# A change to a kernel

A Trainium2 kernel in raw Bass. Each change is traced through the code before it is run; then its result is given, and at the end why.

## The inputs

From the reference program:

~~~python
D_MODEL = 1024
BATCH = 1
SEQ = 256
DEPTH = 2
N_MEM = 256
RMS_EPS = 1e-6
N_SUBNORMS = 6
ML_HEADS = 4
ML_QK_DIM = D_MODEL // 2 // ML_HEADS
ML_V_DIM = D_MODEL // ML_HEADS
ML_CHUNK = 64
ML_GATE_CAP = 15.0
ML_IN_WIDTH = 2 * ML_HEADS * ML_QK_DIM + 2 * D_MODEL + 2 * ML_HEADS
SB_HEADS = 16
SB_HEAD_DIM = D_MODEL // SB_HEADS
SB_BLOCK = 128
XA_HEADS = 4
XA_HEAD_DIM = D_MODEL // XA_HEADS
D_FF = -(-8 * D_MODEL // (3 * 256)) * 256
N_ML_LAYERS = (DEPTH + 1) // 2
N_SB_LAYERS = DEPTH // 2
DEPTH_2 = 1
CHUNK = 64
Q_BLOCK = 128
EPS = 1e-6
HG_HEADS = 4
HG_DK = 128
HG_DV = 128
HG_WIDTH = HG_HEADS * HG_DK
FOX_HEADS = 8
FOX_DH = 64
FOX_WIDTH = FOX_HEADS * FOX_DH
MEM_HEADS = 4
MEM_DH = 128
MEM_WIDTH = MEM_HEADS * MEM_DH
N_BRANCH = 3
D_FF_2 = 2816
CONV_W = 3
IN_SPLITS = (HG_WIDTH, HG_WIDTH, HG_WIDTH, HG_WIDTH,
             FOX_WIDTH, FOX_WIDTH, FOX_WIDTH, FOX_HEADS,
             MEM_WIDTH, N_BRANCH * D_MODEL)
_drawn_inputs = setup_inputs
def setup_inputs(seed=0):
    out = dict(first_inputs(seed))
    for name, value in second_inputs(seed + 1).items():
        if name != "x":
            out[name + "_2"] = value
    return out
def setup_inputs(seed=0):
    import zlib
    import numpy as np
    out = dict(_drawn_inputs(seed))
    spreads = {}
    factors = {'ml_head_gain': 2.983,
     'mem_2': 2.677,
     'norm_mix_g_2': 8.0,
     'norm_mem_g_2': 8.0,
     'hgrn_lb_logits_2': 8.0,
     'hgrn_norm_g_2': 8.0,
     'fox_f_bias_2': 8.0,
     'fox_q_norm_g_2': 8.0,
     'fox_k_norm_g_2': 8.0,
     'mem_q_norm_g_2': 8.0,
     'mem_k_norm_g_2': 8.0,
     'norm_ffn_g_2': 8.0,
     'ffn_conv_b_2': 27.442}
    for name, (base, spread) in spreads.items():
        noise = np.random.default_rng([zlib.crc32(name.encode()), seed]).standard_normal(out[name].shape)
        drawn = base * np.exp(spread * noise) if base else spread * noise
        out[name] = __import__('jax').numpy.asarray(drawn.astype(out[name].dtype))
    for name, factor in factors.items():
        out[name] = (out[name] * factor).astype(out[name].dtype)
    return out
~~~

## The kernel

This version passes the check below. Parts that the changes do not touch are left out, as marked.

~~~python
from contextlib import ExitStack
import concourse.bass as bass
from concourse import mybir
ALU = mybir.AluOpType
ACT = mybir.ActivationFunctionType
AX = mybir.AxisListType
F32 = mybir.dt.float32
BF16 = mybir.dt.bfloat16
F32R = mybir.dt.float32r
U8 = mybir.dt.uint8
EPS = 1e-6
BIG = -1.0e30
D = 1024
NT = 2
FF = 2816
FT = FF // 128
NJ = FT // 2
# ... lines 18 to 31 stand in the diff
        1), ("am0", 1)),
        "ml_act": (("mlq1", 1), ("ml_ig", 1), ("ml_fg", 1), ("ml_lf", 1), ("mlk1", 1), ("ml_em", 1), ("lb_exp", 1)),
        "ml_dve": (("mlq0", 1), ("ml_b15", 1), ("ml_a", 1), ("ml_d", 1), ("ml_ng", 1), ("mlk0", 1), ("ml_acol", 1),
        ("lb_e", 1)),
        "m2_act": (("mk_act", 1), ("mv_act", 1), ("h_ln", 1), ("hi_act", 1), ("fq_act", 1), ("fk_act", 1), ("f_ln",
        1), ("h_A01", 1), ("fv_act", 1), ("mq_act", 1)),
        "m2_dve": (("mk_dve", 1), ("mv_dve", 1), ("h_k", 1), ("h_G", 1), ("hi_dve", 1), ("fq_dve", 1), ("fk_dve", 1),
        ("f_u", 1), ("f_min", 1), ("f_c", 1), ("f_ng", 1), ("fv_dve", 1), ("f_gq", 1), ("f_cc", 1), ("mq_dve", 1)),
        "heads_T": (("ya_T", 4), ("fqT_T", 4), ("fkT_T", 4), ("mkT_T", 4), ("mqT_T", 4)),
        "heads_a": (("fqT_a", 2), ("fkT_a", 2), ("mkT_a", 2), ("mqT_a", 2)),
        "heads_d": (("fqT_d", 2), ("fkT_d", 2), ("mkT_d", 2), ("mqT_d", 2)),
        "heads_n": (("fq_n", 2), ("fk_n", 2), ("mq_n", 2), ("mk_n", 2)),
}
class Piece:
    def __init__(self, n, of, raw, hi, lo):
        self.n, self.of, self.raw, self.hi, self.lo = n, of, raw, hi, lo
class Chunk:
    def __init__(self, n, src, view, pieces, tm_no, cut):
        self.n, self.src, self.view, self.pieces, self.tm_no, self.cut = n, src, view, pieces, tm_no, cut
        self.end = pieces[-1].n + 1
class Rows:
    def __init__(self, h, l, sem, need):
        self.h, self.l, self.sem, self.need, self.met = h, l, sem, need, 0
# ... lines 55 to 59 left out
def build_program(nc, I, out):
    ctx = ExitStack()
    with ctx:
        def sb(name, shape, dt=F32):
            return ctx.enter_context(nc.sbuf_tensor(name, shape, dt))
        ps = ctx.enter_context(nc.psum_tensor("ps", [128, 8, 512], F32))
# ... lines 66 to 70 left out
        RR = sb("RR", [128, 11264], F32R)
# ... lines 72 to 88 left out
        ar = sb("ar", [128, 13056])
        def reg(off, n):
            return ar[:, off:off + n]
        def rr(off, k):
            return RR[:, off:off + 256 * k].rearrange("p (k t) -> p k t", t=256)
        taken = [0]
        def stat(n):
            o = taken[0]
            taken[0] += n
            return st[:, o:o + n]
# ... lines 99 to 104 stand in the diff
        mem_n = [reg(5648, 2048).rearrange("p (t d) -> p t d", t=2), reg(6144, 2048).rearrange("p (t d) -> p t d", t=2)]
        def heads(x, n):
            return x.rearrange("p (h d) -> p h d", h=n)
        def two(x):
            return x.rearrange("p (a c) -> p a c", a=2)
        x2 = I["x"].rearrange("o (t p) d -> p (o t) d", p=128)
        m1 = I["mem"].rearrange("o (t p) d -> p (o t) d", p=128)
        m2 = I["mem_2"].rearrange("o (t p) d -> p (o t) d", p=128)
        o2 = out.rearrange("o (t p) d -> p (o t) d", p=128)
        def gain1(l, i):
# ... lines 115 to 119 left out
        C = {}
        order = []
        pieces = []
# ... lines 123 to 216 left out
        def end(name):
            return C[name].end
        S = {}
        for name in NAMES.split():
            S[name] = ctx.enter_context(nc.semaphore(name))
        before = {}
# ... lines 223 to 239 left out
        q3 = reg(0, 1024).rearrange("p (h t) -> p h t", h=4)
        k3 = reg(1024, 1024).rearrange("p (h t) -> p h t", h=4)
        V4 = reg(2048, 2064).rearrange("p (t h d) -> p t h d", t=2, h=4)
        DP = reg(4112, 1536).rearrange("p (h c) -> p h c", h=4)
        og = reg(5648, 2048).rearrange("p (t d) -> p t d", t=2)
        sq = reg(9488, 512)
        rows = reg(7696, 1792).rearrange("p (n t) -> p n t", t=256)
        ig, fg, spc, av, mv_, dv, ng = (rows[0:4, i, :] for i in range(7))
        xq = [reg(512 * i, 512).rearrange("p (k t) -> p k t", k=2) for i in range(3)]
        P_of = [[reg(b + 512 * i, 512).rearrange("p (t m) -> p t m", t=2) for i in range(3)] for b in (1536, 1536, 5120)]
# ... lines 250 to 255 stand in the diff
        Sp = [reg(6144 + 768 * i, 768).rearrange("p (h c) -> p h c", h=2) for i in range(3)]
        Aw = [reg(8448 + 768 * i, 768).rearrange("p (h c) -> p h c", h=2) for i in range(2)]
        Oh2 = [r[:, 0:2, :] for r in Hr] + [XTh[:, 6:8, :]]
        Ol2 = [r[:, 2:4, :] for r in Hr] + [XTl[:, 6:8, :]]
        mk = Vx[:, 0, :].rearrange("p (t d) -> p t d", t=2)
        mv = Vx[:, 1, :].rearrange("p (t d) -> p t d", t=2)
        hq, hf, hk, hG = (reg(1024 * i, 1024).rearrange("p (h t) -> p h t", h=4) for i in range(4))
        KQ = [reg(4096, 1024), reg(1024, 1024)]
        Am = reg(5120, 1024).rearrange("p (g t) -> p g t", g=8)
        A01 = reg(6144, 512).rearrange("p (h t) -> p h t", h=4)
        hi = reg(6656, 1024).rearrange("p (t d) -> p t d", t=2)
        hg = reg(7680, 1024).rearrange("p (t d) -> p t d", t=2)
        fq, fk, fv, mq = (reg(8704 + 1024 * i, 1024).rearrange("p (t d) -> p t d", t=2) for i in range(4))
        fl, fc = reg(12800, 256)[0:8, :], fcr[:, :]
# ... lines 270 to 272 left out
        sqa = [Kx[:, 4 * i:4 * i + 4, :].rearrange("p k t -> p (k t)") for i in range(2)] + [reg(7680, 1024), reg(5120, 1024)]
        hn_src = [(fq, 8), (fk, 8), (mq, 4), (mk, 4)]
        yah, yal, ybh, ybl, ych, ycl = (rr(4096 + 1024 * i, 4) for i in range(6))
        mkT = reg(3072, 1024).rearrange("p (k t) -> p k t", k=4)
# ... lines 277 to 279 left out
        PTf = reg(1536, 1536).rearrange("p (h c) -> p h c", h=4)
        mg = reg(8704, 2048).rearrange("p (t d) -> p t d", t=2)
        bt = reg(10752, 1024)
# ... lines 283 to 290 left out
        def tensor_program(pe):
            def fm(name, X, bank):
                for i, p in enumerate(C[name].pieces):
                    o = ps[:, bank, 256 * i:256 * i + 256]
                    pe.wait_ge(S["w_lo"], p.n + 1)
                    for k in range(8):
                        if X.met <= k:
                            pe.wait_ge(X.sem, X.need[k])
                            X.met = k + 1
                        pe.matmul(o, p.hi[:, k, :], X.h[:, k, :], start=k == 0, stop=False)
# ... lines 301 to 306 stand in the diff
                    r = slice(128 * t, 128 * t + 128)
                    if t and second:
                        pe.wait_ge(*at(*second))
                    for i, p in enumerate(C[name].pieces):
                        if not t:
                            pe.wait_ge(S["w_lo"], p.n + 1)
                        for k in range(2):
                            g = k0 + 2 * i + k
                            if X.met <= g:
                                pe.wait_ge(X.sem, X.need[g])
                                X.met = g + 1
                            pe.matmul(o, X.h[:, g, r], p.hi[:, k, :], start=g == 0, stop=False)
                            pe.matmul(o, X.h[:, g, r], p.lo[:, k, :], start=False, stop=False)
                            m = pe.matmul(o, X.l[:, g, r], p.hi[:, k, :], start=False, stop=g == K - 1)
                        if t:
                            m.then_inc(S["w_used"], 1)
                    if not t:
                        m.then_inc(S["tm_first"], 1)
            def gate_rows(name, X, bank, m, n):
                p, = C[name].pieces
                pe.wait_ge(S["w_lo"], p.n + 1)
# ... lines 328 to 333 left out
                t.then_inc(S["w_used"], 1)
            def turn(src, nk, sem, need, banks, done, own=False):
                for t in range(NT):
                    pe.wait_ge(*at(sem, need[t]))
# ... lines 338 to 354 left out
            def scores(l, h, q, k, nk):
# ... lines 356 to 360 left out
                m.then_inc(S["xs"], 1)
            def weights(l, h):
                pe.wait_ge(S["xp"], 4 * l + h + 1)
                if h:
                    pe.wait_ge(S["xt"], 4 * l + h)
# ... lines 366 to 369 left out
                s.then_inc(S["xw"], 1)
            def outputs(l, h, v, nk):
                pe.wait_ge(S["xt"], 4 * l + h + 1)
                if h:
                    pe.wait_ge(S["xo"], 4 * l + h)
# ... lines 375 to 379 left out
                s.then_inc(S["xv"], 1)
            def cross_attention(l, X, between):
                O = Rows(XTh, XTl, S["xo"], [4 * l + k // 2 + 1 for k in range(8)])
                for i in range(7):
                    if i < 4:
                        if i == 0:
                            pe.wait_ge(X.sem, X.need[2])
                        fm(f"xq{l}_{i}", X, i)
                    if 1 <= i < 5:
                        h = i - 1
                        if h < 2:
                            pe.wait_ge(S["K_act"], 2 * l + 2)
                            pe.wait_ge(S["K_dve"], 2 * l + 2)
                        else:
                            pe.wait_ge(S["xe"], 4 * l + h - 1)
                        pe.wait_ge(S["xq"], 4 * l + h + 1)
                        scores(l, h, xq[h % 3], Kx[:, 2 * h:2 * h + 2, :], 2)
                    if 2 <= i < 6:
                        if i == 2:
                            pe.wait_ge(S["V_dve"], 2 * l + 2)
                            if l:
                                pe.wait_ge(S["m_lo"], 16)
                        weights(l, i - 2)
                    if i >= 3:
                        if i == 3:
                            pe.wait_ge(S["V_act"], 2 * l + 2)
                        outputs(l, i - 3, Vx, 2)
                    if i in between:
                        between[i]()
                    if i in (4, 5):
                        out_chunk(f"xo{l}_", i - 4, O)
# ... lines 411 to 417 stand in the diff
                    pe.wait_ge(S["f_lo"], e)
                    h = Hr[j % 3]
                    pp = C[f"d{f}_{j}"].pieces
                    for i, t in ([(0, 0), (1, 0), (0, 1), (1, 1)] if last else [(0, 0), (0, 1), (1, 0), (1, 1)]):
                        p = pp[i]
                        if not t:
                            pe.wait_ge(S["w_lo"], p.n + 1)
                        r = slice(128 * t, 128 * t + 128)
                        for half in range(2):
                            o, c = ps[:, 2 * t + half, :], slice(512 * half, 512 * half + 512)
                            pe.matmul(o, h[:, i, r], p.hi[:, 0, c], start=j == 0 and i == 0, stop=False)
                            pe.matmul(o, h[:, i, r], p.lo[:, 0, c], start=False, stop=False)
                            m = pe.matmul(o, h[:, 2 + i, r], p.hi[:, 0, c], start=False, stop=last and i == 1)
                        if t:
                            m.then_inc(S["w_used"], 1)
# ... lines 433 to 444 stand in the diff
                down(NJ - 1)
            pe.wait_ge(S["g1_in"], 16)
            pe.wait_ge(*at("ident", 1))
            pe.transpose(ps[:, 6, 0:96], grows[0:96, 0, :], ident[0:96, 0:96]).then_inc(S["gains_T"], 1)
            X = norm_rows(0)
            pe.wait_ge(S["n_lo"], 3)
            fm("mlq0", X, 0)
            fm("mlq1", X, 1)
            gate_rows("mlg", X, 2, 4, 2)
            fm("mlk0", X, 3)
            pe.wait_ge(*at("mlq0", 1))
            fm("mlk1", X, 0)
# ... lines 457 to 464 left out
            m.then_inc(S["ml_cols"], 1)
# ... lines 466 to 468 left out
            for h in (1, 2, 3, 0):
# ... lines 470 to 476 left out
                pe.matmul(ps[:, b, 256:384], sel, ng[:, 128:256], start=False, stop=True,
                          skip_group_check=True).then_inc(S["ml_log"], 1)
            pe.wait_ge(S["ml_dec"], 4)
            pe.wait_ge(S["g2_in"], 13 * 16)
            pe.transpose(ps[:, 6, 0:53], grows[0:53, 1, :], ident[0:53, 0:53]).then_inc(S["gains_T"], 1)
            pe.wait_ge(S["gains"], 2)
# ... lines 483 to 486 left out
            pe.wait_ge(S["m_lo"], 4)
            for h in range(4):
                b = 4 + h
                pe.matmul(ps[:, b, 0:256], k3[:, h, 0:128], q3[:, h, :], start=True, stop=True)
                pe.matmul(ps[:, b, 256:384], k3[:, h, 128:256], q3[:, h, 128:256], start=True, stop=True).then_inc(S["ml_qk"], 1)
            pe.wait_ge(S["ml_p"], 4)
            mem_rows(0, 1)
            pe.wait_ge(S["mlv_act"], 1)
            tm("mlo0a", X, 0, 8, (1, 2), ("mlv_dve", 1))
            tm("mlo0b", X, 4, 8, (1, 2))
            pe.wait_ge(S["mlv_act"], 2)
# ... lines 498 to 500 left out
            pe.wait_ge(S["m_lo"], 8)
            pe.wait_ge(*at("v_ones", 1))
            for h in range(4):
                pe.matmul(ps[:, 4 + h, 0:257], DP[:, h, 0:128], V4[:, 0, h, 0:257], start=True, stop=True).then_inc(S["ml_num"], 1)
            pe.wait_ge(S["ml_og"], 4)
            keys(0, 0, 0, M)
            pe.wait_ge(S["ml_hs"], 1)
            for h in range(4):
                pe.matmul(ps[:, 4 + h, 0:257], DP[:, h, 128:256], V4[:, 0, h, 0:257], start=True, stop=False)
                pe.matmul(ps[:, 4 + h, 0:257], DP[:, h, 256:384], V4[:, 1, h, 0:257], start=False, stop=True).then_inc(S["ml_num"], 1)
            keys(0, 1, 1, M)
            pe.wait_ge(S["K_dve"], 1)
            keys(0, 2, 0, M)
            pe.wait_ge(S["ml_hs"], 2)
            values(0, 0, "a", M)
            pe.wait_ge(S["K_dve"], 2)
            pe.wait_ge(S["K_act"], 1)
            turn(xn, 8, "ml_z", (1, 2), (0, 1, 2, 3), "z_T")
            values(0, 0, "b", M)
            O = Rows(XTh, XTl, S["z_lo"], [k + 1 for k in range(8)])
            pe.wait_ge(S["z_lo"], 3)
            out_chunk("mlw", 0, O, ("z_lo", 7))
            out_chunk("mlw", 1, O, ("z_lo", 8))
            out_chunk("mlw", 2, O)
            out_chunk("mlw", 3, O)
            keys(0, 3, 5, M)
            pe.wait_ge(S["V_dve"], 1)
            pe.wait_ge(S["V_act"], 1)
            values(0, 1, "a", M)
            X = norm_rows(1)
            values(0, 1, "b", M)
            cross_attention(0, X, {})
            pe.wait_ge(S["xe"], 4)
            keys(1, 0, 4, M)
# ... lines 535 to 541 stand in the diff
            values(1, 0, "b", M)
            X = norm_rows(3)
            sb_O = Rows(Tiles([Hr[i // 2][:, i % 2, :] for i in range(6)] + [XTh[:, 6, :], XTh[:, 7, :]]),
                        Tiles([Hr[i // 2][:, 2 + i % 2, :] for i in range(6)] + [XTl[:, 6, :], XTl[:, 7, :]]),
                        S["sb_lo"], [k // 2 + 1 for k in range(8)])
            def sb_scores(p):
                for h in range(2):
                    o = ps[:, 4 + 2 * (p % 2) + h, :]
                    r = slice(64 * h, 64 * h + 64)
                    pe.matmul(o[:, 0:128], identb[:, :], mStr[:, :], start=True, stop=False, skip_group_check=True)
# ... lines 552 to 555 left out
                m.then_inc(S["sb_z"], 1)
            def sb_weights(p):
                pe.wait_ge(S["sb_sp"], p + 1)
# ... lines 559 to 564 left out
                m.then_inc(S["sb_w"], 1)
            def sb_values(p):
                c = 256 * (p % 2)
                pe.wait_ge(S["sb_a"], p + 1)
# ... lines 569 to 575 left out
                m.then_inc(S["sb_v"], 1)
            for i in range(10):
                if i == 0:
                    pe.wait_ge(X.sem, X.need[2])
# ... lines 580 to 582 left out
                    pe.wait_ge(S["V_dve"], 3)
                    pe.wait_ge(S["V_act"], 3)
# ... lines 585 to 589 left out
                if i == 2:
                    pe.wait_ge(S["sb_k"], 2)
                    fm("sbq2", X, 0)
                if i == 3:
                    pe.wait_ge(S["sbv_dve"], 1)
                    fm("sbk2", X, 1)
                    pe.wait_ge(S["sbv_act"], 1)
                    fm("sbq3", X, 2)
                if i == 4:
                    pe.wait_ge(S["sb_q"], 3)
                    tm("sbv1a", X, 0, 8, (0, 1), ("sb_k", 3))
                    tm("sbv1b", X, 4, 8, (0, 1))
                if i == 5:
                    pe.wait_ge(S["sb_q"], 4)
                    fm("sbk3", X, 2)
                if i == 6:
                    pe.wait_ge(S["sbv_act"], 2)
                    keys(1, 3, 1, M)
                if i == 7:
                    pe.wait_ge(S["sbv_dve"], 2)
                    out_chunk("sbo", 0, sb_O, ("sb_k", 4))
                if i < 8:
                    if i >= 2:
                        pe.wait_ge(S["sb_a"], i - 1)
                    if i % 2 == 0:
                        pe.wait_ge(S["sb_q"], i // 2 + 1)
                        pe.wait_ge(S["sb_k"], i // 2 + 1)
# ... lines 617 to 619 left out
                if i >= 2:
                    p = i - 2
                    if p % 4 == 0:
                        pe.wait_ge(S["sbv_dve"], p // 4 + 1)
                        pe.wait_ge(S["sbv_act"], p // 4 + 1)
                    if p >= 2 and p % 2 == 0:
                        pe.wait_ge(S["sb_lo"], p // 2)
                    sb_values(p)
            pe.wait_ge(S["K_act"], 4)
# ... lines 629 to 631 left out
            pe.wait_ge(S["g3_in"], 32)
            pe.transpose(ps[:, 4, 0:88], grows[0:88, 2, :], ident[0:88, 0:88]).then_inc(S["gains_T"], 1)
# ... lines 634 to 636 left out
            def mem2_half(part):
                if part == 0:
                    pe.wait_ge(S["V_dve"], 4)
                    pe.wait_ge(S["V_act"], 4)
                    pe.wait_ge(S["gains"], 3)
                else:
                    pe.wait_ge(S["m_lo"], 12)
# ... lines 644 to 655 left out
            pe.wait_ge(X.sem, X.need[2])
# ... lines 657 to 660 left out
            def level(j, i):
                n = 128 if i == 7 else 64
                b0 = 4 + 2 * (j % 2)
                if i == 7:
                    pe.wait_ge(*at("h_k", 1))
                    pe.wait_ge(S["h_q"], 2)
                    pair = [(k8[:, g, :], q8[:, g, :]) for g in range(8)]
                else:
                    pe.wait_ge(S["h_m1"], i + 1)
                    pe.wait_ge(S["h_m2"], i + 1)
# ... lines 671 to 673 left out
                    else:
                        pe.wait_ge(S["h_cp"], j - 1)
# ... lines 676 to 680 left out
                m.then_inc(S["h_A"], 1)
            pe.wait_ge(S["h_q"], 1)
# ... lines 683 to 795 left out
            for i in range(7):
                if i == 1:
                    pe.wait_ge(S["gate"], 3)
                    tm("gate3a", X, 0, 8, (0, 1), ("gate", 4))
                    tm("gate3b", X, 4, 8, (0, 1))
                if i == 2:
                    pe.wait_ge(S["gate"], 5)
                    tm("gate4a", X, 0, 8, (2, 3), ("gate", 6))
                    tm("gate4b", X, 4, 8, (2, 3))
                if i == 3:
                    pe.wait_ge(S["gate"], 7)
                    tm("gate5a", X, 0, 8, (0, 1), ("gate", 8))
                    tm("gate5b", X, 4, 8, (0, 1))
                if i == 4:
                    pe.wait_ge(S["gate"], 9)
                    tm("br00a", Ya, 0, 4, (2, 3), ("gate", 10))
                if i == 5:
                    pe.wait_ge(S["gate"], 11)
                    tm("br01a", Ya, 0, 4, (0, 1), ("gate", 12))
                if i == 6:
                    pe.wait_ge(S["mg0"], 1)
                    tm("br10a", Yb, 0, 4, (2, 3), ("mg0", 2))
                if 1 <= i < 5:
# ... lines 819 to 824 left out
                    if h >= 2:
                        pe.wait_ge(S["xe"], 8 + h - 1)
# ... lines 827 to 831 left out
            pe.wait_ge(S["mg0"], 4)
            tm("br20a", Yc, 0, 4, (1, 3), ("mt", 2))
            pe.wait_ge(S["mg0"], 3)
            tm("br11a", Yb, 0, 4, (0, 2), ("mt", 1))
            turn(mg[:, :, 0:512], 4, "mg", (3, 4), (4, 5, 6, 7), "mT_T", own=True)
            pe.wait_ge(S["mt"], 3)
            tm("br21a", Yc, 0, 4, (1, 3), ("mt", 4))
            Xm = Rows(XTh, XTl, S["mT_lo"], [k + 1 for k in range(8)])
            pe.wait_ge(S["mt"], 5)
            out_chunk("mo", 0, Xm, ("mt", 6))
            turn(mg[:, :, 512:1024], 4, "mg", (7, 8), (4, 5, 6, 7), "mT_T", own=True)
            pe.wait_ge(S["mt"], 7)
# ... lines 844 to 848 left out
        def scalar_program(act):
            made = [0]
            own = [0]
            def hi_to(n):
                while made[0] < min(n, len(pieces)):
# ... lines 854 to 856 left out
                    if p.n >= NSP:
                        act.wait_ge(S["w_used"], p.n - NSP + 1)
                    act.activation(p.hi, p.raw, ACT.Copy).then_inc(S["w_hi"], 1)
                    made[0] += 1
            def past(name):
                hi_to(end(name) + NSP)
            def step(i):
                own[0] += 1
                i.then_inc(S["act_step"], 1)
                return own[0]
            def squares(no):
                for t in range(NT):
                    if no == 0:
                        act.wait_ge(S[f"x_in{t}"], 16)
                    else:
                        act.wait_ge(S["resid"], 2 * no - 1 + t)
                    act.activation(xn[:, t, :], xr[:, t, :], ACT.Square, accum_out=n_st[no][t][0]).then_inc(S["n_sq"], 1)
            def mem_squares(i):
                for t in range(NT):
                    act.wait_ge(S[f"mem{i}_in{t}"], 16)
                    act.activation(mem_n[i][:, t, :], mem_tm[:, t, :], ACT.Square, accum_out=m_st[i][t][0]).then_inc(S["m_sq"], 1)
            def norm_hi(no, g):
                for k in range(8):
                    b, half = half_bank(k, (0, 1, 2, 3))
                    act.wait_ge(S["n_T"], 8 * no + k + (1 if half else 3))
                    if half:
                        act.wait_ge(S["n_lo"], 8 * no + k - 1)
                    act.activation(XTh[:, k, :], ps[:, b, 256 * half:256 * half + 256], ACT.Copy,
                                   scale=g[:, k:k + 1]).then_inc(S["n_hi"], 1)
            def mem_hi(i, part, g):
                for k in range(4):
                    b, half = half_bank(k, (6, 7))
                    act.wait_ge(S["m_T"], 8 * i + 4 * part + k + (1 if half else 3))
                    if half:
                        act.wait_ge(S["m_lo"], 8 * i + 4 * part + k - 1)
                    act.activation(memTh[:, 4 * part + k, :], ps[:, b, 256 * half:256 * half + 256], ACT.Copy,
                                   scale=g[:, 4 * part + k:4 * part + k + 1]).then_inc(S["m_hi"], 1)
            def post_squares(i, first, second):
                for t in range(NT):
                    sem, v = (first, second)[t]
                    act.wait_ge(*at(sem, v))
                    act.activation(heads(xn[:, t, :], 2), ps[:, 2 * t:2 * t + 2, :], ACT.Square,
                                   accum_out=pa_st[i][t][0]).then_inc(S["pa_sq"], 1)
            def evac(dst, name, bank, sem, t=1):
                act.wait_ge(*((S["w_used"], end(name)) if t else (S["tm_first"], C[name].tm_no)))
                act.activation(dst, ps[:, bank, :], ACT.Copy).then_inc(S[sem], 1)
            def through(dst, f, name, banks, sem):
                for t in range(NT):
                    act.wait_ge(*((S["w_used"], end(name)) if t else (S["tm_first"], C[name].tm_no)))
                    act.activation(dst(t), ps[:, banks[t], :], f).then_inc(S[sem], 1)
            def exps(l, h, scale):
                act.wait_ge(S["xm"], 4 * l + h + 1)
# ... lines 909 to 912 left out
                e.then_inc(S["xe"], 1)
            def weights(l, h):
                act.wait_ge(S["xw"], 4 * l + h + 1)
                act.activation(PT_of[l][h % 2], two(ps[:, 6, :]), ACT.Copy).then_inc(S["xt"], 1)
            def outputs(l, h, nk, dst):
                act.wait_ge(S["xv"], 4 * l + h + 1)
                act.activation(dst[:, h * nk:h * nk + nk, :].rearrange("p a t -> p (a t)"), ps[:, 7, 0:256 * nk],
                               ACT.Copy).then_inc(S["xo_hi"], 1)
            def cross_attention(l, between):
                for i in range(7):
                    if i < 4:
                        past(f"xq{l}_{i}")
                    if 1 <= i < 5:
                        exps(l, i - 1, 256.0 ** -0.5)
                    if 2 <= i < 6:
                        weights(l, i - 2)
                    if i >= 3:
                        outputs(l, i - 3, 2, XTh)
                    if i in between:
                        between[i]()
                    if i in (4, 5):
                        past(f"xo{l}_{i - 4}")
                past(f"xo{l}_2")
# ... lines 936 to 959 stand in the diff
                    act.activation(Hr[j % 3][:, 0:2, :].rearrange("p a t -> p (a t)"), f_prod[j % 2],
                                   ACT.Copy).then_inc(S["f_hi"], 1)
                    if j >= 2:
                        past(f"d{f}_{j - 2}")
                past(f"d{f}_{NJ - 2}")
            act.dma_start(grows[0:96, 0, :], I["norm_gains"].rearrange("l i (k p) -> (l i k) p", p=128)).then_inc(S["g1_in"], 16)
            act.dma_start(gb[0:4, 0:1], I["ml_b_gate"][:, 0:4].rearrange("o p -> p o")).then_inc(S["gb_in"], 16)
            act.dma_start(gb[0:4, 1:2], I["ml_b_gate"][:, 4:8].rearrange("o p -> p o")).then_inc(S["gb_in"], 16)
            act.wait_ge(*at("mhalf", 1))
            step(act.activation(junk, mhalf[:, :], ACT.Square))
            squares(0)
            hi_to(2)
            act.wait_ge(S["gains"], 1)
# ... lines 973 to 976 left out
            act.wait_ge(S["w_used"], end("mlq1"))
            act.activation(q3[:, 2:4, :], two(ps[:, 1, :]), ACT.Copy).then_inc(S["mlq1"], 1)
            past("mlg")
            act.wait_ge(S["w_used"], end("mlg"))
# ... lines 981 to 984 left out
            act.wait_ge(S["act_step"], step(act.activation(fg, fg, ACT.Exp, scale=-15.0)))
# ... lines 986 to 988 left out
            act.wait_ge(S["w_used"], end("mlk1"))
            act.activation(k3[:, 2:4, :], two(ps[:, 0, :]), ACT.Copy).then_inc(S["mlk1"], 1)
# ... lines 991 to 994 left out
            for n, h in enumerate((1, 2, 3, 0)):
                act.wait_ge(S["ml_log"], n + 1)
                act.activation(DP[:, h, 0:256], ps[:, 4 + h, 0:256], ACT.Exp, bias=acol[:, h:h + 1])
                act.activation(DP[:, h, 256:384], ps[:, 4 + h, 256:384], ACT.Exp, bias=acol[:, 8 + h:9 + h]).then_inc(S["ml_dec"], 1)
            act.wait_ge(S["tm_first"], C["mlv0b"].tm_no)
            act.activation(V4[:, 0, 0:2, 0:256], two(ps[:, 1, :]), ACT.Copy).then_inc(S["mlv_act"], 1)
            act.wait_ge(S["gains"], 2)
            mem_hi(0, 0, gain2(0))
            past("mlv1b")
            act.wait_ge(S["tm_first"], C["mlv1b"].tm_no)
            act.activation(V4[:, 0, 2:4, 0:256], two(ps[:, 3, :]), ACT.Copy).then_inc(S["mlv_act"], 1)
# ... lines 1006 to 1009 left out
            act.wait_ge(S["m_x"], 2)
# ... lines 1011 to 1013 left out
            for t in range(NT):
                act.wait_ge(S["ml_hs"], t + 1)
                for h in range(4):
                    if t or h:
                        act.wait_ge(S["h_sq"], 4 * t + h)
                    act.activation(sq[:, 0:256], heads(xn[:, t, :], 4)[:, h, :], ACT.Square,
                                   accum_out=h_st[t][0][:, h:h + 1]).then_inc(S["h_sq"], 1)
# ... lines 1021 to 1023 left out
            act.wait_ge(S["w_used"], end("K0_1"))
            act.activation(Kx[:, 2:4, :], two(ps[:, 1, :]), ACT.Copy).then_inc(S["K_act"], 1)
# ... lines 1026 to 1028 left out
            for k in range(8):
                b, half = half_bank(k, (0, 1, 2, 3))
                act.wait_ge(S["z_T"], k + (1 if half else 3))
                if half:
                    act.wait_ge(S["z_lo"], k - 1)
                act.activation(XTh[:, k, :], ps[:, b, 256 * half:256 * half + 256], ACT.Copy,
                               scale=g[:, k:k + 1]).then_inc(S["z_hi"], 1)
# ... lines 1036 to 1042 left out
            act.wait_ge(S["w_used"], end("K0_3"))
            act.activation(Kx[:, 6:8, :], two(ps[:, 5, :]), ACT.Copy).then_inc(S["K_act"], 1)
# ... lines 1045 to 1054 left out
            act.wait_ge(S["w_used"], end("K1_1"))
            act.activation(Kx[:, 2:4, :], two(ps[:, 5, :]), ACT.Copy).then_inc(S["K_act"], 1)
# ... lines 1057 to 1066 left out
            def sb_q(c):
                past(f"sbq{c}")
                act.wait_ge(S["w_used"], end(f"sbq{c}"))
                act.activation(qT[:, 2 * c:2 * c + 2, :], two(ps[:, (0, 2, 0, 2)[c], :]), ACT.Copy,
                               scale=0.125).then_inc(S["sb_q"], 1)
            for i in range(10):
# ... lines 1073 to 1090 left out
                if i == 6:
                    past("K1_3")
                    act.wait_ge(S["w_used"], end("K1_3"))
                    act.activation(Kx[:, 6:8, :], two(ps[:, 1, :]), ACT.Copy).then_inc(S["K_act"], 1)
                if i == 7:
                    past("sbo0")
                if i < 8:
                    b, s = 4 + 2 * (i % 2), Sp[i % 3]
                    act.wait_ge(S["sb_z"], i + 1)
# ... lines 1100 to 1227 left out
            def gate(i, banks):
                through(lambda t: sig(i, t), ACT.Sigmoid, f"gate{i}b", banks, "gate")
            def fox_outputs(g):
                act.wait_ge(S["fx_v"], g + 1)
                act.activation(ybh[:, 2 * g:2 * g + 2, :], two(ps[:, 4, :]), ACT.Copy).then_inc(S["yb_hi"], 1)
# ... lines 1233 to 1275 left out
            act.wait_ge(S["gains"], 3)
            feed_forward(2)
        def vector_program(dve):
            made = [0]
            own = [0]
            def lo_to(n):
                while made[0] < min(n, len(pieces)):
                    p = pieces[made[0]]
                    dve.wait_ge(S["w_hi"], p.n + 1)
                    dve.tensor_tensor(p.lo, p.raw, p.hi.bitcast(F32), ALU.subtract).then_inc(S["w_lo"], 1)
                    made[0] += 1
            def past(name):
                lo_to(end(name) + NSP)
            def step(i):
                own[0] += 1
                i.then_inc(S["dve_step"], 1)
                return own[0]
            def gain_columns(i):
                n, o, b = ((96, 0, 6), (53, 96, 6), (88, 149, 4))[i]
                dve.wait_ge(S["gains_T"], i + 1)
                dve.tensor_copy(gcol[:, o:o + n], ps[:, b, 0:n]).then_inc(S["gains"], 1)
            def normed(no):
                for t in range(NT):
                    dve.wait_ge(S["n_r"], 2 * no + t + 1)
                    dve.tensor_scalar(xn[:, t, :], xr[:, t, :], n_st[no][t][2], None, ALU.mult).then_inc(S["n_x"], 1)
            def mem_normed(i):
                for t in range(NT):
                    dve.wait_ge(S["m_r"], 2 * i + t + 1)
                    dve.tensor_scalar(mem_n[i][:, t, :], mem_tm[:, t, :], m_st[i][t][2], None, ALU.mult).then_inc(S["m_x"], 1)
            def rest(h, l, bank, half, g, sem, need, done):
                dve.wait_ge(*at(sem, need))
# ... lines 1307 to 1317 left out
            def post_add(i):
                for t in range(NT):
                    dve.wait_ge(S["pa_sq"], 2 * i + t + 1)
                    dve.wait_ge(S[f"row_in{i}"], 16)
                    dve.tensor_tensor(heads(xn[:, t, :], 2), ps[:, 2 * t:2 * t + 2, :], heads(grow[:, i % 4, :], 2),
                                      ALU.mult).then_inc(S["pa_m"], 1)
                    dve.wait_ge(S["pa_m"], 2 * i + t + 1)
                    dve.wait_ge(S["pa_r"], 2 * i + t + 1)
                    dve.scalar_tensor_tensor(xr[:, t, :], xn[:, t, :], pa_st[i][t][2], xr[:, t, :], ALU.mult,
                                             ALU.add).then_inc(S["resid"], 1)
            def plain_add(first, second):
                for t in range(NT):
                    dve.wait_ge(S[(first, second)[t][0]], (first, second)[t][1])
                    dve.tensor_tensor(heads(xr[:, t, :], 2), heads(xr[:, t, :], 2), ps[:, 2 * t:2 * t + 2, :],
                                      ALU.add).then_inc(S["resid"], 1)
            def pair(dst, name, bank, sem):
                dve.wait_ge(S["w_used"], end(name))
                dve.tensor_copy(dst, two(ps[:, bank, :])).then_inc(S[sem], 1)
            def first_tile(dst, name, bank, sem):
                dve.wait_ge(S["tm_first"], C[name].tm_no)
                dve.tensor_copy(dst, ps[:, bank, :]).then_inc(S[sem], 1)
            def soft(l, h, scale):
                nm, ns, sm, ri = xa_st[l][h]
                P = P_of[l][h % 3]
                dve.wait_ge(S["xs"], 4 * l + h + 1)
                dve.wait_ge(S["dve_step"], step(dve.tensor_reduce(nm, two(ps[:, 4 + h % 2, :]), AX.X, ALU.max, negate=True)))
                dve.tensor_scalar(ns, nm, scale, None, ALU.mult).then_inc(S["xm"], 1)
                dve.wait_ge(S["xe"], 4 * l + h + 1)
                dve.wait_ge(S["dve_step"], step(dve.reciprocal(ri, sm)))
                dve.tensor_tensor(P, P, ri.unsqueeze(2).to_broadcast([128, 2, 256]), ALU.mult).then_inc(S["xp"], 1)
            def outputs(l, h, nk, dh, dl):
                dve.wait_ge(S["xo_hi"], 4 * l + h + 1)
                dve.tensor_tensor(dl[:, h * nk:h * nk + nk, :].rearrange("p a t -> p (a t)"), ps[:, 7, 0:256 * nk],
                                  dh[:, h * nk:h * nk + nk, :].rearrange("p a t -> p (a t)").bitcast(F32),
                                  ALU.subtract).then_inc(S["xo"], 1)
            def cross_attention(l, between):
                for i in range(7):
                    if i < 4:
                        past(f"xq{l}_{i}")
                        pair(xq[i % 3], f"xq{l}_{i}", i, "xq")
                    if 1 <= i < 5:
                        soft(l, i - 1, 256.0 ** -0.5)
                    if i >= 3:
                        outputs(l, i - 3, 2, XTh, XTl)
                    if i in between:
                        between[i]()
                    if i in (4, 5):
                        past(f"xo{l}_{i - 4}")
                past(f"xo{l}_2")
            def feed_forward(f):
# ... lines 1368 to 1376 stand in the diff
                            dve.wait_ge(S["dve_step"], step(dve.scalar_tensor_tensor(
                                tmp[:, i, 1:256], a4[:, i, 0:255], taps(1, k), tmp[:, i, 1:256], ALU.mult, ALU.add)))
# ... lines 1379 to 1387 stand in the diff
                                      ALU.subtract).then_inc(S["f_lo"], 1)
                    if j >= 2:
                        past(f"d{f}_{j - 2}")
                past(f"d{f}_{NJ - 2}")
            gain_columns(0)
            normed(0)
            lo_to(2)
            norm_lo(0, gain1(0, 0))
            lo_to(4)
            past("mlq0")
# ... lines 1398 to 1400 left out
            dve.wait_ge(S["gb_in"], 32)
            dve.tensor_scalar(b15[0:4, :], gb[0:4, 0:2], 1.0 / 15.0, None, ALU.mult).then_inc(S["ml_b15"], 1)
            dve.wait_ge(*at("ones", 1))
            dve.wait_ge(*at("ml_lf", 1))
            dve.wait_ge(S["dve_step"], step(dve.tensor_tensor_scan(spc, onesf[0:4, :], fg, 0.0, ALU.mult, ALU.add)))
            dve.scalar_tensor_tensor(av, ig, 15.0, spc, ALU.mult, ALU.add).then_inc(S["ml_a"], 1)
            dve.wait_ge(*at("ml_a", 1))
            dve.wait_ge(S["dve_step"], step(dve.tensor_tensor_scan(mv_, av, av, 0.0, ALU.max, ALU.max)))
            dve.tensor_tensor(dv, spc, mv_, ALU.subtract).then_inc(S["ml_d"], 1)
            dve.tensor_scalar(ng, mv_, -1.0, None, ALU.mult).then_inc(S["ml_ng"], 1)
# ... lines 1411 to 1416 left out
            dve.wait_ge(S["ml_cols"], 1)
            dve.tensor_copy(acol, ps[:, 4, 0:16]).then_inc(S["ml_acol"], 1)
            dve.wait_ge(S["w_used"], end("mlv0b"))
            dve.tensor_copy(V4[:, 1, 0:2, 0:256], two(ps[:, 2, :])).then_inc(S["mlv_dve"], 1)
# ... lines 1421 to 1424 left out
            for h in range(4):
                dve.wait_ge(S["ml_qk"], h + 1)
                dve.wait_ge(S["ml_dec"], 4)
                dve.scalar_tensor_tensor(DP[:, h, :], ps[:, 4 + h, 0:384], 128.0 ** -0.5, DP[:, h, :], ALU.mult,
                                         ALU.mult).then_inc(S["ml_p"], 1)
            dve.wait_ge(S["w_used"], end("mlv1b"))
            dve.tensor_copy(V4[:, 1, 2:4, 0:256], two(ps[:, 0, :])).then_inc(S["mlv_dve"], 1)
            mem_lo(0, 1, gain2(0))
            l0, l1 = gcol[:, 136:140], gcol[:, 140:144]
            dve.wait_ge(S["gains"], 2)
            dve.wait_ge(S["dve_step"], step(dve.tensor_tensor(lb_mx, l0, l1, ALU.max)))
# ... lines 1436 to 1438 left out
            dve.wait_ge(S["dve_step"], step(dve.tensor_tensor(lb_sum, lb_e[:, 0:4], lb_e[:, 4:8], ALU.add)))
            dve.wait_ge(S["dve_step"], step(dve.reciprocal(lb_sum, lb_sum)))
            dve.wait_ge(S["dve_step"], step(dve.tensor_tensor(lb, lb_e[:, 0:4], lb_sum, ALU.mult)))
# ... lines 1442 to 1444 left out
            for t in range(NT):
                dn, rd, dm = den_st[t]
                hs = heads(xn[:, t, :], 4)
                dve.wait_ge(S["ml_num"], 4 * t + 4)
                dve.wait_ge(S["dve_step"], step(dve.tensor_copy(dn, ps[:, 4:8, 256:257].rearrange("p h o -> p (h o)"))))
                dve.wait_ge(*at("ml_em", 1))
                dve.wait_ge(S["dve_step"], step(dve.scalar_tensor_tensor(dm, dn, -1.0, emc[:, 8 * t + 4:8 * t + 8],
                                                                         ALU.mult, ALU.max)))
                dve.wait_ge(S["dve_step"], step(dve.tensor_tensor(dn, dn, dm, ALU.max)))
                dve.wait_ge(S["dve_step"], step(dve.reciprocal(rd, dn)))
                dve.tensor_tensor(hs, ps[:, 4:8, 0:256], rd.unsqueeze(2).to_broadcast([128, 4, 256]),
                                  ALU.mult).then_inc(S["ml_hs"], 1)
                dve.wait_ge(S["h_r"], t + 1)
                dve.wait_ge(S["ml_og"], 4)
# ... lines 1459 to 1461 left out
                z.then_inc(S["ml_z"], 1)
# ... lines 1463 to 1502 left out
            def sb_k(c):
# ... lines 1504 to 1531 left out
                    dve.scalar_tensor_tensor(s, ps[:, b:b + 2, 0:384], 0.0, s, ALU.max, ALU.add).then_inc(S["sb_sp"], 1)
# ... lines 1533 to 1535 left out
                    dve.tensor_tensor(Ol2[p], two(ps[:, 3, :]), Oh2[p].bitcast(F32), ALU.subtract).then_inc(S["sb_lo"], 1)
# ... lines 1537 to 1585 left out
                dve.tensor_tensor(early(kq, L), early(kq, L), early(kflat, L), ALU.mult).then_inc(S["h_m1"], 1)
# ... lines 1587 to 1645 left out
            dve.tensor_tensor(kq7[:, :, 0, :], kq7[:, :, 0, :], k4[:, :, 0, :], ALU.mult).then_inc(S["h_m1"], 1)
# ... lines 1647 to 1656 left out
            dve.wait_ge(S["dve_step"], step(dve.scalar_tensor_tensor(fl, fl, 0.0, fc, ALU.min, ALU.subtract)))
# ... lines 1658 to 1664 left out
                dve.tensor_reduce(ho_st[t][0], heads(KQ[0][:, 512 * t:512 * t + 512], 4), AX.X, ALU.add).then_inc(S["ho_ss"], 1)
# ... lines 1666 to 1673 left out
                dve.tensor_tensor(hg[:, t, :], hg[:, t, :], o, ALU.mult).then_inc(S["h_z"], 1)
# ... lines 1675 to 1700 left out
                    dve.wait_ge(S["dve_step"], step(dve.tensor_reduce(m, ps[:, 4:8, cols[t]], AX.X, ALU.max)))
                    dve.wait_ge(S["dve_step"], step(dve.tensor_tensor(m, m, fcol, ALU.add)))
                    dve.tensor_tensor(m, fcol, m, ALU.subtract).then_inc(S["fx_m"], 1)
# ... lines 1704 to 1712 left out
                    dve.tensor_copy(PTf[:, h4, :], ps[:, 4 + h4, 0:384]).then_inc(S["fx_pd"], 1)
# ... lines 1714 to 1742 left out
                    dve.tensor_tensor(bt[:, 512 * t:512 * t + 512], ps[:, banks[t], :], sig(i, t), ALU.mult).then_inc(S["mt"], 1)
# ... lines 1744 to 1785 left out
                pool.wait_ge(S["pool_step"], step(pool.tensor_scalar(m, ss, 1.0 / cnt, EPS, ALU.mult, ALU.add)))
# ... lines 1787 to 1884 left out
                pool.tensor_tensor(kq, kq, late(qflat, 1 << i), ALU.mult).then_inc(S["h_m2"], 1)
            head_norm(0)
            pool.wait_ge(S["h_e"], 16)
            pool.tensor_tensor(kq7[:, :, 1, :], kq7[:, :, 1, :], q4[:, :, 1, :], ALU.mult).then_inc(S["h_m2"], 1)
# ... lines 1889 to 1900 left out
                    pool.tensor_tensor(dst, dst, bt[:, 512 * t:512 * t + 512], ALU.add).then_inc(S["mg"], 1)
# ... lines 1902 to 1951 left out
~~~

## The check

Each version is built for the chip and then run in the instruction-level simulator with its race detector on. The run must end, and the outputs must be finite and agree with the reference within bounds. A version can fail by a data race, a semaphore race, a deadlock, NaN or inf, wrong values, a read of memory that it has not written, or a refusal by the build. The simulator fills memory that was never written with NaN and refuses most reads of bytes that still belong to an earlier tile. The race detector takes semaphore waits and drains, with what follows from them, as order. Queue order serves between TensorE's matmuls and transposes, except in the row-tile case below; on another engine it does not order a compute instruction's write after an earlier compute instruction's read, whatever the distance. It also counts as data races, when nothing orders them, two engines on one PSUM bank and 32-partition quadrant, reads included; two matmuls from different row tiles of one tiling mode into one bank and quadrant; and two Pool instructions in which different Q7 cores both read or both write the same 16 partitions, the cores being counted from each operand's start partition. A wait on an engine's compute instruction covers its earlier compute instructions. Most reads of SBUF or PSUM bytes last written under another tensor's name are refused, padding included.

## Change 1, to the kernel above

~~~diff
--- before.py
+++ after.py
@@ -18,14 +18,14 @@
 NRAW = 3
 NSP = 4
 NAMES = """
-K_act K_dve V_act V_dve act_step constants dve_step f_act f_cols f_conv f_first f_hi f_lo f_prod f_tap2 fb_in
-fx_e fx_m fx_p fx_pa fx_pd fx_s fx_t fx_v g1_in g2_in g3_in gains gains_T gate gb_in h_A h_A01m h_cp h_d h_e
-h_f h_m1 h_m2 h_n h_o h_q h_r h_sq h_z heads_T heads_a heads_d heads_n hg_act hn_r hn_sq hn_ss ho_r ho_sq
-ho_ss m2_act m2_dve mT_T mT_hi mT_lo m_T m_hi m_lo m_r m_sq m_x mem0_in0 mem0_in1 mem1_in0 mem1_in1 mg mg0
-ml_act ml_cols ml_dec ml_dve ml_hs ml_log ml_num ml_og ml_p ml_qk ml_z mlv_act mlv_dve mt n_T n_hi n_lo n_r
-n_sq n_x out pa_m pa_r pa_sq pool_step resid row_in0 row_in1 row_in2 row_in3 row_in4 row_in5 sb_a sb_hi sb_k
-sb_ln sb_lo sb_q sb_sp sb_v sb_w sb_z sbv_act sbv_dve tm_first w_hi w_lo w_raw0 w_raw1 w_raw2 w_used x_in0
-x_in1 xe xm xo xo_hi xp xq xs xt xv xw ya_hi ya_lo yb_hi yb_lo z_T z_hi z_lo
+K_act K_dve V_act V_dve act_step constants dve_step f_act f_cols f_conv f_first f_gate f_hi f_lo f_prod
+f_tap2 f_up fb_in fx_e fx_m fx_p fx_pa fx_pd fx_s fx_t fx_v g1_in g2_in g3_in gains gains_T gate gb_in h_A
+h_A01m h_cp h_d h_e h_f h_m1 h_m2 h_n h_o h_q h_r h_sq h_z heads_T heads_a heads_d heads_n hg_act hn_r hn_sq
+hn_ss ho_r ho_sq ho_ss m2_act m2_dve mT_T mT_hi mT_lo m_T m_hi m_lo m_r m_sq m_x mem0_in0 mem0_in1 mem1_in0
+mem1_in1 mg mg0 ml_act ml_cols ml_dec ml_dve ml_hs ml_log ml_num ml_og ml_p ml_qk ml_z mlv_act mlv_dve mt n_T
+n_hi n_lo n_r n_sq n_x out pa_m pa_r pa_sq pool_step resid row_in0 row_in1 row_in2 row_in3 row_in4 row_in5
+sb_a sb_hi sb_k sb_ln sb_lo sb_q sb_sp sb_v sb_w sb_z sbv_act sbv_dve tm_first w_hi w_lo w_raw0 w_raw1 w_raw2
+w_used x_in0 x_in1 xe xm xo xo_hi xp xq xs xt xv xw ya_hi ya_lo yb_hi yb_lo z_T z_hi z_lo
 """
 SHARED = {
         "constants": (("mhalf", 1), ("ident", 1), ("identb", 1), ("masks", 3), ("ones", 3), ("levels", 1), ("v_ones",
@@ -99,6 +99,7 @@
         def stats(n):
             return [(stat(n), stat(n), stat(n)) for _ in range(NT)]
         XTh, XTl, memTh, memTl = rr(0, 8), rr(2048, 8), rr(4096, 8), rr(6144, 8)
+        XT2 = RR[:, 0:4096].rearrange("p (a k t) -> p k a t", a=2, t=256)
         Hr = [rr(8192 + 1024 * i, 4) for i in range(3)]
         grows = reg(12288, 384).rearrange("p (n c) -> p n c", n=3)
         mem_tm = reg(10240, 2048).rearrange("p (t d) -> p t d", t=2)
@@ -250,6 +251,7 @@
         PT_of = [[reg(b + 1536 + 512 * i, 512).rearrange("p (m t) -> p m t", m=2) for i in range(2)] for b in (1536, 1536, 5120)]
         f_tmp = [reg(512 * i, 512) for i in range(2)]
         f_prod = [reg(1024 + 512 * i, 512) for i in range(2)]
+        f_sum = [reg(2048 + 512 * i, 512) for i in range(2)]
         qT = reg(0, 2048).rearrange("p (k t) -> p k t", k=8)
         kT = reg(2048, 2048).rearrange("p (k t) -> p k t", k=8)
         Vs = reg(4096, 2048).rearrange("p (t d) -> p t d", t=2)
@@ -301,6 +303,18 @@
                         pe.matmul(o, p.hi[:, k, :], X.l[:, k, :], start=False, stop=False)
                         m = pe.matmul(o, p.lo[:, k, :], X.h[:, k, :], start=False, stop=k == 7)
                     m.then_inc(S["w_used"], 1)
+            def wide(p, X, bank):
+                pe.wait_ge(S["w_lo"], p.n + 1)
+                for k in range(8):
+                    if X.met <= k:
+                        pe.wait_ge(X.sem, X.need[k])
+                        X.met = k + 1
+                    for part in ("hi", "lo") if k == 0 else ("lo", "hi"):
+                        if part == "hi":
+                            m = pe.matmul(two(ps[:, bank, :]), p.hi[:, k, :], XT2[:, k, :, :], start=k == 0, stop=k == 7)
+                        else:
+                            pe.matmul(ps[:, bank, 0:256], p.lo[:, k, :], X.h[:, k, :], start=False, stop=False)
+                m.then_inc(S["w_used"], 1)
             def tm(name, X, k0, K, banks, second=None):
                 for t in range(NT):
                     o = ps[:, banks[t], :]
@@ -411,7 +425,6 @@
                 out_chunk(f"xo{l}_", 2, O)
                 out_chunk(f"xo{l}_", 3, O)
             def feed_forward(f, X):
-                act_done = "f_act" if f < 2 else "f_conv"
                 def down(j):
                     e = NJ * f + j + 1
                     last = j == NJ - 1
@@ -433,12 +446,16 @@
                         elif last and i == 1:
                             m.then_inc(S["f_first"], 1)
                 for j in range(NJ):
-                    if j >= 2:
-                        pe.wait_ge(S[act_done], NJ * (f if f < 2 else 0) + j - 1)
-                    fm(f"g{f}_{j}", X, 4 + 2 * (j % 2))
-                    if j >= 2:
-                        pe.wait_ge(S["f_prod"], NJ * f + j - 1)
-                    fm(f"u{f}_{j}", X, 5 + 2 * (j % 2))
+                    if j >= 1:
+                        pe.wait_ge(S["f_gate"], NJ * f + j)
+                    for i, p in enumerate(C[f"g{f}_{j}"].pieces):
+                        wide(p, X, 4 + i)
+                    if j >= 1:
+                        pe.wait_ge(S["f_up"], NJ * f + j)
+                    elif f == 0:
+                        pe.wait_ge(S["K_dve"], 4)
+                    for i, p in enumerate(C[f"u{f}_{j}"].pieces):
+                        wide(p, X, 6 + i)
                     if j >= 2:
                         down(j - 2)
                 down(NJ - 2)
@@ -535,7 +552,7 @@
             keys(1, 1, 5, M)
             X = norm_rows(2)
             keys(1, 2, 6, M)
-            pe.wait_ge(S["K_dve"], 4)
+            pe.wait_ge(S["K_dve"], 3)
             pe.wait_ge(S["K_act"], 3)
             feed_forward(0, X)
             values(1, 0, "a", M)
@@ -936,24 +953,22 @@
             def feed_forward(f):
                 def hidden(j):
                     e = NJ * f + j + 1
-                    b, tmp = 4 + 2 * (j % 2), f_tmp[j % 2]
-                    act.wait_ge(S["w_used"], end(f"g{f}_{j}"))
-                    if j >= 2:
-                        act.wait_ge(S["f_prod"], e - 2)
+                    tmp = f_tmp[j % 2]
+                    act.wait_ge(S["f_gate"], e)
                     if f < 2:
-                        act.activation(tmp, ps[:, b, :], ACT.Silu).then_inc(S["f_act"], 1)
+                        act.activation(tmp, f_sum[j % 2], ACT.Silu).then_inc(S["f_act"], 1)
                         return
                     for i in range(2):
                         k = 2 * j + i
-                        c = act.activation(two(tmp)[:, i, :], ps[:, b, 256 * i:256 * i + 256], ACT.Identity,
+                        c = act.activation(two(tmp)[:, i, :], two(f_sum[j % 2])[:, i, :], ACT.Identity,
                                            scale=taps(2, k), bias=taps(3, k))
                     c.then_inc(S["f_tap2"], 1)
                     act.wait_ge(S["f_conv"], j + 1)
                     act.activation(tmp, tmp, ACT.Gelu).then_inc(S["f_act"], 1)
                 for j in range(NJ):
                     past(f"g{f}_{j}")
+                    hidden(j)
                     past(f"u{f}_{j}")
-                    hidden(j)
                     act.wait_ge(S["f_prod"], NJ * f + j + 1)
                     if j >= 3:
                         act.wait_ge(S["w_used"], end(f"d{f}_{j - 3}"))
@@ -1368,9 +1383,10 @@
                 for j in range(NJ):
                     e = NJ * f + j + 1
                     past(f"g{f}_{j}")
-                    past(f"u{f}_{j}")
+                    dve.wait_ge(S["w_used"], end(f"g{f}_{j}"))
+                    dve.tensor_reduce(two(f_sum[j % 2]), ps[:, 4:6, :].rearrange("p b (a t) -> p b t a", a=2), AX.X, ALU.add).then_inc(S["f_gate"], 1)
                     if f == 2:
-                        a4, tmp = two(ps[:, 4 + 2 * (j % 2), :]), two(f_tmp[j % 2])
+                        a4, tmp = two(f_sum[j % 2]), two(f_tmp[j % 2])
                         dve.wait_ge(S["f_tap2"], j + 1)
                         for i in range(2):
                             k = 2 * j + i
@@ -1379,9 +1395,12 @@
                             c = dve.scalar_tensor_tensor(tmp[:, i, 2:256], a4[:, i, 0:254], taps(0, k), tmp[:, i, 2:256],
                                                          ALU.mult, ALU.add)
                         c.then_inc(S["f_conv"], 1)
+                    past(f"u{f}_{j}")
                     dve.wait_ge(S["w_used"], end(f"u{f}_{j}"))
+                    dve.tensor_reduce(two(f_prod[j % 2]), ps[:, 6:8, :].rearrange("p b (a t) -> p b t a", a=2), AX.X, ALU.add).then_inc(S["f_up"], 1)
                     dve.wait_ge(S["f_act"], e)
-                    dve.tensor_tensor(f_prod[j % 2], ps[:, 5 + 2 * (j % 2), :], f_tmp[j % 2], ALU.mult).then_inc(S["f_prod"], 1)
+                    dve.wait_ge(S["f_up"], e)
+                    dve.tensor_tensor(f_prod[j % 2], f_prod[j % 2], f_tmp[j % 2], ALU.mult).then_inc(S["f_prod"], 1)
                     dve.wait_ge(S["f_hi"], e)
                     dve.tensor_tensor(Hr[j % 3][:, 2:4, :].rearrange("p a t -> p (a t)"), f_prod[j % 2],
                                       Hr[j % 3][:, 0:2, :].rearrange("p a t -> p (a t)").bitcast(F32),
~~~

### Trace

1. The hunks in order.
   - `NAMES` gains `f_gate` and `f_up`.
   - `XT2` is a second view of RR[0:4096].
   - `f_sum` is two 512-column slots, ar 2048..3071.
   - `wide` is a new matmul routine, one full bank per piece.
   - The PE feed-forward moves gates to banks 4,5 and ups to 6,7, with new waits.
   - The wait before `feed_forward(0, X)` drops from `K_dve` 4 to 3.
   - ACT reads `f_sum`, drops its `w_used` and `f_prod` waits, and runs `hidden(j)` before `past(u)`.
   - DVE adds two `tensor_reduce` and an in-place product.

2. `XT2` with "p (a k t) -> p k a t": a=0 is RR 0..2047, `XTh`; a=1 is 2048..4095, `XTl`. At k=7 the two runs start at 1792 and 3840, exactly `XTh[:, 7]` and `XTl[:, 7]`. The base tensor is the same RR, so names agree. `X.need[k]` is waited before both, as in `fm`.

3. Does `wide` compute hi·Xh + hi·Xl + lo·Xh? At k=0 the "hi" matmul runs first with start, clears the bank and overwrites all 512 columns. Then lo·Xh adds into 0:256, where bits are set. For k=1..7 both add, and the last is the full-width "hi" with stop. Column t plus column 256+t is the wanted sum. The width of 512 fp32 is one bank, which the Trainium skill's PSUM page allows. The half-width middle matmuls carry no `skip_group_check`, but they lie wholly inside the open region and neither start nor stop it. The Trainium skill does not say what the group check tests; a small doubt stays.

4. Reduction shapes. `ps[:, 4:6, :]` becomes [128, 2, 256, 2]; reducing X gives [128, 2, 256], which is `two(f_sum[j % 2])`, with b as the piece index. Old layout: piece i in columns 256i. It matches. One PSUM input, fp32 output in SBUF: legal for VectorE. The same holds for banks 6,7 into `f_prod`.

5. `w_used` still rises once per piece, in piece order, so `end(...)` values keep their meaning. DVE waits `end(g)` for both gate pieces and `end(u)` for both ups.

6. Banks at j=0, f=0. K1_0 is in bank 4, K1_1 in 5, K1_2 in 6. `K_dve` counts 3 for K1_0 and 4 for K1_2; `K_act` 3 is K1_1. Gates wait `K_dve` 3 and `K_act` 3. Ups take `elif f == 0: pe.wait_ge(S["K_dve"], 4)`, before bank 6. Bank 7 last held attention outputs, read by ACT then DVE; `out_chunk` waits on `xo` 4, after both reads. Closed.

7. Banks at j=0 for f=1 and 2. For f=1, the scores of head 3 in bank 5 are behind `xp`, and banks 6 and 7 are behind `mk_dve` and `mk_act`. For f=2, the turn into banks 4..7 must be fully read for `Xm.need[7]` inside `mo2`. The lines around the third gains transpose (bank 4) are left out; bank 4 was already the first gate bank, so its timing is not earlier.

8. Bank reuse at j=1: gates wait `f_gate` NJ·f+1, the reduce of trip 0; ups wait `f_up` NJ·f+1. At j=5, f=1: 16 and 16, trip 4 being number 16. At j=10, f=2: 32. Totals reach 33. The DVE reads 4,5 while PE writes 6,7, so no shared bank. ACT no longer reads these. After the last trip `down(NJ - 1)` waits `f_lo`, later in the DVE queue than both reduces.

9. `f_tmp` lost ACT's wait on `f_prod` e-2. Is the DVE's read at j-2 ordered before ACT's write at j? ACT at j-1 ran `act.wait_ge(S["f_prod"], NJ * f + j + 1)` with its own j, value e-1, which covers e-2. At j=0 of a later f, the previous last trip's wait covers it. At f=0, j=0, slot 0 overlays `xq[0]`, read by PE; ACT waits `f_gate` 1, which follows `w_used` end(g0_0), and matmuls complete in order.

10. `f_sum` slot reuse: DVE writes trip j after waiting `f_act` e-1 at j-1, which covers ACT's reads at j-2. For f=2 the DVE conv reads at j-2 precede `f_conv`, which ACT waits before `f_act`. Its own read-after-write: ACT waits `f_gate`, then raises `f_tap2`, which DVE waits before reading `a4`. Closed by transitivity.

11. What else lives at ar 2048..3071? `P_of[0]` and `P_of[1]` slots 1,2 lie there, read by PE before the gate's `w_used`, and written by ACT before `xe`, which DVE waited. `kT` and `hk` come later; their writers follow `f_act`. At f=2 `PTf` overlaps and is dead by then. `mem_n[1]` starts at 6144, `mem_tm` at 10240, `grows` at 12288: no overlap. Some fox and sigmoid regions are left out, though their last reads lead through `mt` and PE.

12. `f_prod` is written earlier now, before `f_act`. Earlier readers of the slot are ACT's `f_hi` and DVE's `f_lo` at j-2. DVE waited `f_hi` e-1 at j-1; ACT raised that after `f_prod` e-1, an instruction behind `f_lo` e-2 in DVE's queue. Both reads are covered. The in-place product waits `f_up` e for its own reduce. At f=0, j=0 slot 0 overlays `xq[2]`, whose PE reads precede `w_used`.

13. Can the new order lock? ACT: past(g), hidden, past(u). DVE: past(g), reduce, conv, past(u), reduce, product. Hidden needs `f_gate`, before DVE's past(u). Past(u) on DVE needs `w_hi` up to end(u)+4, made by ACT after hidden, whose `f_conv` is also before DVE's past(u). ACT's past(u) waits PE using u_j, which needs `f_up` of j-1 and `w_lo` of u_j, made by the preceding past. Raw slots trail by three chunks: ACT's highest piece there has index end(u)+3, needing lo through end(g), made before DVE's past(g). PE's `down(j - 2)` comes after, on `f_lo` of j-2. No cycle in trips 0, 1, 5 or 10.

14. Weighing. No certain fault appears. The riskiest new access is DVE's early write of `f_prod[j % 2]`, closed by `dve.wait_ge(S["f_hi"], e)` of the previous trip. The residual risk is the group check on half-bank accumulation and regions in left-out lines. The forecast is a pass.

Verdict before the run: it passes the check (chance of passing: 87 in 100).

### Result

The version passed the check. It also gave the right result on a Trainium2 chip.

## Why change 1 passed

A near version deadlocked:

~~~text
DeadlockException: Deadlock detected!
simulate(): machine quiescent with 13 timeline(s) still parked — deadlock:
  Core 0: DVE waits for ACT, ACT waits for DVE.
  Core 0: DVE is stuck at I-4160 (TensorTensor, kernel.py:1300): w_hi (Sem220) is 352 and must be >= 353. ACT I-2172 (Activation, kernel.py:876) would add 1, but comes 2 instructions after I-2169, where ACT is stuck; 59 more instructions would add to it.
  Core 0: ACT is stuck at I-2169 (Activation, kernel.py:967): f_conv (Sem109) is 0 and must be >= 1. DVE I-4169 (TensorScalarPtr, kernel.py:1396) would add 1, but comes 5 instructions after I-4160, where DVE is stuck; 10 more instructions would add to it.
[cut]
~~~

From that version to this one:

~~~diff
--- before.py
+++ after.py
@@ -1386,5 +1386,4 @@
                     dve.wait_ge(S["w_used"], end(f"g{f}_{j}"))
                     dve.tensor_reduce(two(f_sum[j % 2]), ps[:, 4:6, :].rearrange("p b (a t) -> p b t a", a=2), AX.X, ALU.add).then_inc(S["f_gate"], 1)
-                    past(f"u{f}_{j}")
                     if f == 2:
                         a4, tmp = two(f_sum[j % 2]), two(f_tmp[j % 2])
@@ -1397,4 +1396,5 @@
                                                          ALU.mult, ALU.add)
                         c.then_inc(S["f_conv"], 1)
+                    past(f"u{f}_{j}")
                     dve.wait_ge(S["w_used"], end(f"u{f}_{j}"))
                     dve.tensor_reduce(two(f_prod[j % 2]), ps[:, 6:8, :].rearrange("p b (a t) -> p b t a", a=2), AX.X, ALU.add).then_inc(S["f_up"], 1)
~~~

The easiest break is the two-way ordering between ACT and DVE in `feed_forward(2)`. ACT now runs `hidden(j)` before `past(f"u{f}_{j}")`, and with `f == 2` that function stops at `act.wait_ge(S["f_conv"], j + 1)`. DVE may therefore need nothing that ACT makes after `hidden(j)` until it has issued `c.then_inc(S["f_conv"], 1)`.

The passing version keeps this. DVE's `past(f"u{f}_{j}")` stands below the convolution, so its waits on `w_hi` come after `f_conv` is raised. What DVE needs from ACT earlier, the `w_hi` counts of `past(f"g{f}_{j}")` and `f_tap2`, ACT supplies before its wait; the matmuls that the `f_gate` reduction reads come from PE and need nothing that ACT makes after that wait.

In the near version `past(f"u{f}_{j}")` stood above `if f == 2:`. The message shows the cycle: DVE I-4160 needs `w_hi` 353 and finds 352. ACT I-2172 would add it, but sits behind I-2169, which needs `f_conv` 1 and finds 0. DVE I-4169 would raise that, behind I-4160. With `NSP` 4, the value 352 fits ACT having completed `past` for the first gate chunk. An `f_conv` of 0 places the stop in trip 0 of `feed_forward(2)`. For `f < 2`, `hidden` returns without that wait, so that cycle cannot arise there. The rule comes from the code's in-order queues and the message.

The trace in hindsight. The forecast was right. Step 13 decided it: it set ACT's order of past(g), hidden, past(u) against DVE's and noted that `f_conv` comes before DVE's past(u), which is the exact line order whose reversal deadlocked. Steps 8 to 12 close the bank, `f_tmp`, `f_sum` and `f_prod` reuse; the recount gives 16 at f=1, j=5, 32 at f=2, j=10 and a total of 33. Steps 7 and 11 rested partly on left-out lines. The result settles step 3's doubt: the group check accepts half-bank accumulation inside the open full-bank group.

To carry over. When a split producer loop (here `hi_to` on ACT, `lo_to` on DVE) is moved around a two-way handshake, list each engine's waits in queue order for every branch, and check that nothing needed before the handshake's increment is made after the other engine's wait for it.
